# A change to a kernel

A Trainium2 kernel in Tile. Each change is traced through the code before it is run; then its result is given, and at the end why.

## The inputs

From the reference program:

~~~python
D_MODEL = 1024
BATCH = 1
SEQ = 512
DEPTH = 2
DEC_BATCH = 8
DEC_SEQ = 4
PAST_LEN = 4096
PAGE_SIZE = 128
N_BRANCH = 4
MIX_W = D_MODEL // N_BRANCH
POOL_WINDOWS = (2, 4, 8, 16)
POOL_GROUPS = len(POOL_WINDOWS)
POOL_GW = MIX_W // POOL_GROUPS
POOL_PAST = max(POOL_WINDOWS) - 1
RET_HEADS = 4
RET_DK = MIX_W // RET_HEADS
RET_DV = MIX_W // RET_HEADS
RET_CHUNK = 128
ROPE_BASE = 10000.0
SC_WIDTH = 3
RWKV_HEADS = 4
RWKV_HD = MIX_W // RWKV_HEADS
LORA_W = 64
LORA_A = 64
LORA_G = 128
RWKV_COLS = 3 * MIX_W + LORA_W + LORA_A + LORA_G
D_FF = 2816
FFN_WIDTH = 3
NORM_EPS = 1e-6
GN_EPS = 1e-6
RWKV_LN_EPS = 64e-5
L2_EPS = 1e-12
COL_POOL = 0
COL_RET = COL_POOL + MIX_W
COL_SC = COL_RET + 4 * MIX_W
COL_RWKV = COL_SC + 3 * MIX_W
COL_GATE = COL_RWKV + RWKV_COLS
IN_COLS = COL_GATE + N_BRANCH * D_MODEL
kernel_name = 'hybrid_pool_ret_sconv_rwkv7_step'
~~~

The reference program's inputs, by name, type and shape:

~~~text
x_prompt: float32 [1, 512, 1024]
x_sample: float32 [8, 4, 1024]
c_prompt: float32 [1, 1024]
c_sample: float32 [8, 1024]
state_pool: float32 [2, 8, 15, 256]
state_ret: float32 [2, 8, 4, 64, 64]
state_sconv: float32 [2, 8, 2, 256]
state_shift: float32 [2, 8, 1024]
state_wkv: float32 [2, 8, 4, 64, 64]
state_ffn: float32 [2, 8, 2, 5632]
w_ada: float32 [2, 1024, 6144]
b_ada: float32 [2, 6144]
norm1_g: float32 [2, 1024]
norm2_g: float32 [2, 1024]
w_in: float32 [2, 1024, 7168]
pool_w: float32 [2, 4, 64, 64]
pool_scale: float32 [2, 256]
sc_w: float32 [2, 3, 256]
rw_mu: float32 [2, 1024]
rw_w0: float32 [2, 256]
rw_w_lora: float32 [2, 64, 256]
rw_a0: float32 [2, 256]
rw_a_lora: float32 [2, 64, 256]
rw_g_lora: float32 [2, 128, 256]
rw_k_k: float32 [2, 256]
rw_k_a: float32 [2, 256]
rw_r_k: float32 [2, 4, 64]
rw_ln_g: float32 [2, 256]
rw_ln_b: float32 [2, 256]
w_br: float32 [2, 4, 256, 1024]
w_out: float32 [2, 1024, 1024]
w_up: float32 [2, 1024, 5632]
ffn_w: float32 [2, 3, 5632]
w_down: float32 [2, 2816, 1024]
final_g: float32 [1024]
~~~

## The kernel

This version passes the check below. Parts that the changes do not touch are left out, as marked.

~~~python
import math
from contextlib import ExitStack
import numpy as np
import concourse.bass as bass
import concourse.tile as tile
from concourse import mybir
from concourse._compat import with_exitstack
F32 = mybir.dt.float32
F32R = mybir.dt.float32r
AF = mybir.ActivationFunctionType
ALU = mybir.AluOpType
MUL, ADD, SUB, MAX = ALU.mult, ALU.add, ALU.subtract, ALU.max
D = 1024
SEQ = 512
NB = 8
DT = 4
TOK = SEQ + NB * DT
HALF = TOK // 2
PAST_LEN = 4096
D_FF = 2816
NU = 138
KAPPA = -math.exp(-0.5)
RW_UNITS = [22, 23, 18, 19, 16, 17, 20, 21]
SC_UNITS = [10, 14, 12, 11, 15, 13]
PO_UNITS = [0, 1]
RET_UNITS = [2, 4, 6, 8, 3, 5, 7, 9]
FFN_PARTS = [(0, 8), (8, 12), (12, 18), (18, 22)]
C_IDENT, C_ONES, C_BONES, C_TRI, C_TRS, C_MSK, C_MSS, C_RETM, C_RETS, C_MST, C_BM, C_INVC, C_INVW, C_G512, C_G4, C_STK = (
    0, 128, 256, 416, 672, 736, 800, 864, 992, 1024, 1056, 1064, 1094, 1096, 1098, 384)
NCST = 1100
P_G1, P_G2, P_BADA, P_PSC, P_SCW, P_MU, P_A0, P_KK, P_KA, P_RK, P_LNG, P_LNB, P_FFW, P_FG = (
    0, 8, 16, 64, 66, 72, 80, 82, 84, 86, 88, 90, 92, 224)
NPAR = 232
@with_exitstack
def tile_hybrid_step(ctx: ExitStack, tc: tile.TileContext, io: dict):
    nc = tc.nc
    V, S, G, PE = nc.vector, nc.scalar, nc.gpsimd, nc.tensor
    L = io["wst"].shape[0]
    cnt = [0]
    def nm(s):
        cnt[0] += 1
        return f"{s}_{cnt[0]}"
    base = ctx.enter_context(tc.tile_pool(name="base", bufs=1))
    parp = ctx.enter_context(tc.tile_pool(name="parp", bufs=2))
    t4p = ctx.enter_context(tc.tile_pool(name="t4p", bufs=13))
    zrp = ctx.enter_context(tc.tile_pool(name="zrp", bufs=10))
    wp = ctx.enter_context(tc.tile_pool(name="wp", bufs=4))
    drp = ctx.enter_context(tc.tile_pool(name="drp", bufs=2, space=bass.MemoryType.DRAM))
    psd = ctx.enter_context(tc.tile_pool(name="psd", bufs=3, space=bass.MemoryType.PSUM))
    psm = ctx.enter_context(tc.tile_pool(name="psm", bufs=5, space=bass.MemoryType.PSUM))
    def T4(dt=F32, w=(4, TOK)):
        return t4p.tile([128, *w], dt, tag="t4", name=nm("t4"))
    def ZR(n=562, dt=F32):
        return zrp.tile([128, n], dt, tag="zr", name=nm("zr"))
    def PM():
        return psm.tile([128, 512], F32, tag="m", name=nm("pm"))
    def PD():
        return psd.tile([128, 512], F32, tag="d", name=nm("pd"))
    def smp(ap):
        return ap.rearrange("p (b t) -> p b t", t=DT)
    sc = base.tile([128, 8, 32], F32, name="sc")
    S.dma_start(sc, io["ct"])
    cst = base.tile([128, NCST], F32, name="cst")
    S.dma_start(cst[:, 0:C_TRI], io["cst"][:, 0:C_TRI])
    ident = cst[:, C_IDENT:C_IDENT + 128]
    ones = cst[:, C_ONES:C_ONES + 128]
    bones = cst[:, C_BONES:C_BONES + 128]
    eps = base.tile([128, 4], F32, name="eps")
    V.memset(eps[:, 0:1], 1e-6 * 2.0 ** -20)
    V.memset(eps[:, 3:4], 1e-6)
    V.memset(eps[:, 1:2], 64e-5)
    V.memset(eps[:, 2:3], 0.0)
    EPS6, EPSL, ZERO = eps[:, 3:4], eps[:, 1:2], eps[:, 2:3]
    pars = []
    for l in range(L):
        pars.append(parp.tile([128, NPAR], F32, tag="par", name=nm("par")))
    S.dma_start(pars[0], io["par"][0])
    wloaded = {}
    extra_pools = {}
    def load_unit(l, u):
        raw = wp.tile([128, 1024], F32, tag="raw", name=nm("raw"), bufs=3)
        nc.sync.dma_start(raw, io["wst"][l, u])
        dst = extra_pools.get((l, u))
        if dst is None:
            hi = wp.tile([128, 1024], F32R, tag="whi", name=nm("whi"))
            lo = wp.tile([128, 1024], F32R, tag="wlo", name=nm("wlo"))
        else:
            hi, lo = dst()
        S.copy(hi, raw)
        V.tensor_tensor(out=lo, in0=raw, in1=hi, op=SUB)
        wloaded[(l, u)] = (hi, lo)
    order = [(l, u) for l in range(L) for u in range(NU)]
    wpos = [0]
    def prefetch(l, u, ahead):
        while wpos[0] < len(order) and wpos[0] <= l * NU + u + ahead:
            load_unit(*order[wpos[0]])
            wpos[0] += 1
    def getw(l, u, ahead=3):
        prefetch(l, u, ahead)
        return wloaded[(l, u)]
    def mm3(ps, w, s, x, first, last):
        hi, lo = w
        a, b = hi[:, s * 128:(s + 1) * 128], lo[:, s * 128:(s + 1) * 128]
        xh, xl = x
        PE.matmul(ps, lhsT=a, rhs=xh, start=first, stop=False)
        PE.matmul(ps, lhsT=a, rhs=xl, start=False, stop=False)
        PE.matmul(ps, lhsT=b, rhs=xh, start=False, stop=last)
    HS = [(0, HALF), (HALF, TOK)]
    def unit(w, s0, xs, half):
        ps = PD()
        c0, c1 = HS[half]
        n = len(xs)
        for k, (xh, xl) in enumerate(xs):
            mm3(ps[:, :HALF], w, s0 + k, (xh[:, c0:c1], xl[:, c0:c1]), k == 0, k == n - 1)
        return ps
    sgc = ZR(256)
    S.activation(sgc, sc.rearrange("p k j -> p (k j)"), AF.Sigmoid)
    V.tensor_tensor(out=sc.rearrange("p k j -> p (k j)"), in0=sc.rearrange("p k j -> p (k j)"), in1=sgc, op=MUL)
    mods = [parp.tile([128, 48, 9], F32, tag="mod", name=nm("mod")) for _ in range(L)]
    scl = [parp.tile([128, 2, 8, 9], F32, tag="scl", name=nm("scl")) for _ in range(L)]
    def scales(l, secs, ks):
        m = mods[l].rearrange("p (s k) j -> p s k j", k=8)
        for i, (q, pg) in enumerate(((1, P_G1), (4, P_G2))):
            if q in secs:
                V.scalar_tensor_tensor(
                    out=scl[l][:, i, ks, :], in0=m[:, q, ks, :], scalar=1.0,
                    in1=pars[l][:, pg:pg + 8][:, ks].unsqueeze(2).broadcast_to([128, ks.stop - ks.start, 9]), op0=ADD, op1=MUL)
# ... lines 128 to 147 left out
    def ada(l, sec, ns, load):
        W = 256 * ns
# ... lines 150 to 162 left out
        for q in range(2 * ns):
            PE.transpose(pt[:, q * 128:(q + 1) * 128], sb[:, q * 128:(q + 1) * 128], ident)
        V.tensor_tensor(
            out=mods[l][:, 8 * sec:8 * sec + 8 * ns, :].rearrange("p (n q) j -> p n q j", q=2 * ns),
# ... lines 167 to 171 left out
    def ada_load(l, sec, ns):
        def f(k):
            if ns == 1:
                t = wp.tile([128, 1024], F32, tag="raw", name=nm("raw"), bufs=3)
            else:
                t = T4(w=(2176,))[:, 0:2048]
            nc.sync.dma_start(t.rearrange("p (s n) -> p s n", s=ns), io["wada"][l, sec:sec + ns, k].rearrange("s p n -> p s n"))
            return t
        return f
    def ada_all(l, secs, ns):
        for q in secs[::ns]:
            yield from ada(l, q, ns, ada_load(l, q, ns))
    def adv(g, n=1):
        for _ in range(n):
            if next(g, StopIteration) is StopIteration:
                return
    bg, ticks = [], [0]
    def tick():
        ticks[0] += 1
        for every, first, g in bg:
            if ticks[0] >= first and ticks[0] % every == 0:
                adv(g)
    def xk(xt, k):
        return xt[k // 4][:, k % 4, :]
    def sum_sq(acc, x):
        sq = ZR(x.shape[1])
        S.activation(sq, x, AF.Square)
        if acc is None:
            return sq
        V.tensor_tensor(out=acc, in0=acc, in1=sq, op=ADD)
        return acc
    def rstd_of(accs):
# ... lines 204 to 213 left out
        for h in range(len(accs)):
            d = rt if h == 0 else ZR(HALF)
            V.tensor_tensor(out=d[0:n, 0:HALF].rearrange("p (i t) -> p i t", i=4),
                            in0=ident[0:n, 0:n].unsqueeze(1).broadcast_to([n, 4, n]),
                            in1=r[:, 4 * h:4 * h + 4].unsqueeze(2).broadcast_to([n, 4, n]), op=MUL)
            ps = PM()
# ... lines 220 to 222 left out
    def modulate(u, k, half, sA, shA, hh):
        c0, c1 = HS[half]
        npc = HALF if half == 0 else SEQ - HALF
        S.activation(u[:, :npc], u[:, :npc], AF.Identity, bias=shA[:, k, 0:1], scale=sA[:, k, 0:1])
        if half == 1:
            us = smp(u[:, npc:HALF])
            V.tensor_tensor(out=us, in0=us, in1=sA[:, k, 1:9].unsqueeze(2).broadcast_to([128, NB, DT]), op=MUL)
            V.tensor_tensor(out=us, in0=us, in1=shA[:, k, 1:9].unsqueeze(2).broadcast_to([128, NB, DT]), op=ADD)
        split_hilo(u, hh[k // 4][:, k % 4, c0:c1], hh[2 + k // 4][:, k % 4, c0:c1])
    def norm_half(xt, half, acc, sA, shA, hh):
        c0, c1 = HS[half]
        rs = rstd_of([acc])[0]
        yield
        for k in range(8):
            u = ZR(HALF)
            V.tensor_tensor(out=u, in0=xk(xt, k)[:, c0:c1], in1=rs, op=MUL)
            modulate(u, k, half, sA, shA, hh)
            yield
    def norm_final(xt, half, acc):
        c0, c1 = HS[half]
        rs = rstd_of([acc])[0]
        yield
        for k in range(8):
            x = xk(xt, k)[:, c0:c1]
            V.scalar_tensor_tensor(out=x, in0=x, scalar=pars[0][:, P_FG + k:P_FG + k + 1], in1=rs, op0=MUL, op1=MUL)
            nc.sync.dma_start(io["o_y"][:, k, c0:c1], x)
            yield
    def both_halves(run, norm):
        ng = None
        for half in range(2):
            acc = None
            for m in range(8):
                acc = sum_sq(acc, run(m, half))
                if ng:
                    adv(ng, 2 if m else 1)
            if ng:
                adv(ng, 100)
            ng = norm(half, acc)
        return ng
    def new_hh():
        return [T4(F32R) for _ in range(4)]
    def ops_of(hh):
        return [(hh[k // 4][:, k % 4, :], hh[2 + k // 4][:, k % 4, :]) for k in range(8)]
    def residual(xt, m, ps, half, gate):
        c0, c1 = HS[half]
        npc = HALF if half == 0 else SEQ - HALF
        x = xk(xt, m)
        V.scalar_tensor_tensor(out=x[:, c0:c0 + npc], in0=ps[:, :npc], scalar=gate[:, m, 0:1], in1=x[:, c0:c0 + npc],
                               op0=MUL, op1=ADD)
        if half == 1:
            t = ZR(32)
            V.tensor_tensor(out=smp(t), in0=smp(ps[:, npc:HALF]),
                            in1=gate[:, m, 1:9].unsqueeze(2).broadcast_to([128, NB, DT]), op=MUL)
            V.tensor_tensor(out=x[:, SEQ:TOK], in0=x[:, SEQ:TOK], in1=t, op=ADD)
        return x[:, c0:c1]
    def par_rows(par):
        return slice(64 * par, 64 * par + 64)
    def kv_rows(par):
        return slice(64, 128) if par == 0 else slice(0, 64)
    def rsqrt_bones(src_halves, n, scale, bias, out, floor=None):
        for c0, c1 in ((0, HALF), (HALF, TOK)):
            ps = PM()
            PE.matmul(ps[:, :HALF], lhsT=bones, rhs=src_halves[:, c0:c1], start=True, stop=True)
            if floor is not None:
                V.tensor_scalar(out=out[:, c0:c1], in0=ps[:, :HALF], scalar1=floor, scalar2=None, op0=MAX)
                S.activation(out[:, c0:c1], out[:, c0:c1], AF.Ln, bias=ZERO)
            else:
                S.activation(out[:, c0:c1], ps[:, :HALF], AF.Ln, bias=bias, scale=scale)
        S.activation(out[:, 0:TOK], out[:, 0:TOK], AF.Exp, scale=-0.5)
    def split_hilo(src, hi, lo):
        S.copy(hi, src)
        V.tensor_tensor(out=lo, in0=src, in1=hi, op=SUB)
    def rwkv(l, za, zb, M, yD):
        par = pars[l]
        kkb = T4()
        lora = M["lora"]
        sgt = T4(w=(2176,))
        th = sgt[:, 0:TOK]
        sig = sgt[:, 640:640 + 1280].rearrange("p (T c) -> p T c", T=5)
        S.activation(th[0:64, :], za[0:64, 0, :], AF.Tanh)
        G.memset(th[64:65, :], 1.0)
        S.activation(za[:, 1, :], za[:, 1, :], AF.Sigmoid)
        yield
        for T in range(5):
            n = 128 if T < 4 else 32
            psu = PM()
            PE.matmul(psu[0:n, 0:256], lhsT=th[0:65, T * 128:T * 128 + n], rhs=lora[0:65, 0:256], start=True, stop=True)
            S.activation(sig[0:n, T, :], psu[0:n, 0:256], AF.Sigmoid)
        yield
        for p in range(2):
            for c0, c1 in HS:
                ps = PM()
                PE.matmul(ps[:, :HALF], lhsT=lora[64:128, 256 + 128 * p:384 + 128 * p], rhs=za[64:128, 0, c0:c1],
                          start=True, stop=True)
                S.activation(kkb[:, 2 + p, c0:c1], ps[:, :HALF], AF.Sigmoid, bias=par[:, P_A0 + p:P_A0 + p + 1])
        yield
        for p in range(2):
            sq = ZR(TOK)
            S.activation(sq, za[:, 2 + p, :], AF.Square, scale=par[:, P_KK + p:P_KK + p + 1])
            rs = ZR(TOK)
            rsqrt_bones(sq, TOK, None, None, rs, floor=1e-24)
            V.scalar_tensor_tensor(out=kkb[:, p, :], in0=za[:, 2 + p, :], scalar=M["nkk"][:, p:p + 1], in1=rs,
                                   op0=MUL, op1=MUL)
        yield
        for p in range(2):
            tmp = ZR(TOK)
            V.tensor_scalar(out=tmp, in0=kkb[:, 2 + p, :], scalar1=par[:, P_KA + p:P_KA + p + 1],
                            scalar2=M["oma"][:, p:p + 1], op0=MUL, op1=ADD)
            V.scalar_tensor_tensor(out=kkb[:, 2 + p, :], in0=kkb[:, p, :], scalar=-1.0, in1=kkb[:, 2 + p, :], op0=MUL, op1=MUL)
            V.tensor_tensor(out=za[:, 2 + p, :], in0=za[:, 2 + p, :], in1=tmp, op=MUL)
        yield
        LG = [T4(w=(17, 2, 64)) for _ in range(2)]
        BK = T4(w=(17, 2, 64))
        dec = M["dec"]
        bks = None
        for T in range(5):
            n = 128 if T < 4 else 32
            nch = n // 32
            t0 = T * 128
            psc = PM()
            for p in range(2):
                if T < 4:
                    rhs = cst[:, C_TRI:C_TRI + 256]
                else:
                    rhs = cst[0:32, C_TRS:C_TRS + 64]
                PE.matmul(psc[:, 2 * n * p:2 * n * (p + 1)], lhsT=sig[0:n, T, 128 * p:128 * p + 128], rhs=rhs,
                          start=True, stop=True)
            pv = psc[:, 0:4 * n].rearrange("p (q x) -> p q x", q=2)
            e1 = ZR(512)
            E = e1[:, 0:2 * n].rearrange("p (q x) -> p q x", q=2)
            Ei = e1[:, 256:256 + 2 * n].rearrange("p (q x) -> p q x", q=2)
            e2 = ZR(256)
            Ep = e2[:, 0:2 * n].rearrange("p (q x) -> p q x", q=2)
            S.activation(Ep, pv[:, :, n:2 * n], AF.Exp)
            S.activation(E, pv[:, :, 0:n], AF.Exp)
            S.activation(Ei, pv[:, :, 0:n], AF.Exp, scale=-1.0)
            if T < 4:
                G.tensor_copy(dec[:, :, 4 * T:4 * T + 4], E[:, :, 31::32])
            else:
                G.tensor_copy(dec[:, :, 16:24], E[:, :, 3::4])
            for q in range(2):
                r = par_rows(q)
                o = LG[q][r, 4 * T:4 * T + nch, :, :].rearrange("r c p t -> r p c t")
                V.tensor_tensor(
                    out=o[:, :, :, 0:32], in0=kkb[r, 0:2, t0:t0 + n].rearrange("r p (c t) -> r p c t", t=32),
                    in1=Ep[r].rearrange("r p (c t) -> r p c t", t=32), op=MUL)
                V.tensor_tensor(
                    out=o[:, :, :, 32:64], in0=zb[r, 0:2, t0:t0 + n].rearrange("r p (c t) -> r p c t", t=32),
                    in1=E[r].rearrange("r p (c t) -> r p c t", t=32), op=MUL)
            bks = ZR(512)
            bkv = bks[:, 0:4 * n].rearrange("p (w q x) -> p w q x", w=2, q=2)
            V.tensor_tensor(out=bkv[:, 0], in0=kkb[:, 2:4, t0:t0 + n], in1=Ei, op=MUL)
            V.tensor_tensor(out=bkv[:, 1], in0=za[:, 2:4, t0:t0 + n], in1=Ei, op=MUL)
            psA = PM()
            psB = PM()
            for c in range(nch):
                for p in range(2):
                    cc = (c * 2 + p) * 64
                    for w in range(2):
                        for q in range(2):
                            r = par_rows(q)
                            r0 = (64 if q == 0 else 0) + 32 * w
                            PE.matmul(psA[r0:r0 + 32, cc:cc + 64], lhsT=bkv[r, w, p, c * 32:c * 32 + 32],
                                      rhs=LG[q][r, 4 * T + c, p, :], start=True, stop=True)
            for c in range(nch):
                for p in range(2):
                    cc = (c * 2 + p) * 64
                    for w in range(2):
                        for q in range(2):
                            r = par_rows(q)
                            r0 = (64 if q == 0 else 0) + 32 * w
                            PE.matmul(psB[r0:r0 + 32, cc:cc + 64], lhsT=bkv[r, w, p, c * 32:c * 32 + 32],
                                      rhs=ident[r, 64 * q:64 * q + 64], start=True, stop=True)
            mc = C_MSK if T < 4 else C_MSS
            for q in range(2):
                r = kv_rows(q)
                V.tensor_tensor(
                    out=LG[q][r, 4 * T:4 * T + nch, :, :].rearrange("r c p t -> r (c p) t"),
                    in0=psA[r, 0:nch * 128].rearrange("r (x t) -> r x t", t=64),
                    in1=cst[r, mc:mc + 64].unsqueeze(1).broadcast_to([64, 2 * nch, 64]), op=MUL)
            S.copy(BK[:, 4 * T:4 * T + nch, :, :].rearrange("r c p t -> r (c p t)"), psB[:, 0:nch * 128])
            yield
        for p in range(2):
            for c0, c1 in HS:
                ps = PM()
                PE.matmul(ps[:, :HALF], lhsT=lora[:, 512 + 128 * p:640 + 128 * p], rhs=za[:, 1, c0:c1], start=True, stop=True)
                S.copy(kkb[:, p, c0:c1], ps[:, :HALF])
            rk = ZR(TOK)
            V.tensor_tensor(out=rk, in0=zb[:, p, :], in1=za[:, 2 + p, :], op=MUL)
            for c0, c1 in HS:
                ps = PM()
                PE.matmul(ps[:, :HALF], lhsT=M["rkb"][:, p, :], rhs=rk[:, c0:c1], start=True, stop=True)
                V.tensor_tensor(out=kkb[:, 2 + p, c0:c1], in0=ps[:, :HALF], in1=zb[:, 2 + p, c0:c1], op=MUL)
        yield
        scr1 = drp.tile([64, 32, 32], F32, tag="scr1", name=nm("scr1"))
        scr2 = drp.tile([64, 16, 2, 32], F32, tag="scr2", name=nm("scr2"))
        for q in range(2):
            r0 = 64 if q == 0 else 0
            for p in range(2):
                nc.sync.dma_start(scr1[(2 * q + p) * 16:(2 * q + p) * 16 + 16].rearrange("c s t -> s c t"),
                                  LG[q][r0:r0 + 32, 0:16, p, 0:32])
        zaf = za.rearrange("p a b -> p (a b)")
        Nb = zaf[:, 0:1024].rearrange("p (s t) -> p s t", t=32)
        X = zaf[:, 1024:1536].rearrange("p (s t) -> p s t", t=32)
        tm = zaf[:, 1536:2048].rearrange("p (s t) -> p s t", t=32)
        nc.sync.dma_start(Nb[0:64], scr1)
        nc.sync.dma_start(Nb[64:128], scr1)
        nc.sync.dma_start(X, io["xinit"])
        psA2 = PM()
        for p in range(2):
            for q in range(2):
                r = par_rows(q)
                r0 = 64 if q == 0 else 0
                PE.matmul(psA2[r0:r0 + 32, 32 * p:32 * p + 32], lhsT=LG[q][r, 16, p, 0:32], rhs=bkv[r, 0, p, 0:32],
                          start=True, stop=True)
        An = ZR(64)
        IA = ZR(64)
        I2 = ZR(64)
        psN = PM()
        XTs = M["xts"]
        for q in range(2):
            r0 = 64 if q == 0 else 0
            rr = slice(r0, r0 + 32)
            V.tensor_tensor(out=An[rr].rearrange("r (p t) -> r p t", p=2), in0=psA2[rr, 0:64].rearrange("r (p t) -> r p t", p=2),
                            in1=cst[rr, C_MST:C_MST + 32].unsqueeze(1).broadcast_to([32, 2, 32]), op=MUL)
            idb = ident[rr, r0:r0 + 32].unsqueeze(1).broadcast_to([32, 2, 32])
            V.tensor_tensor(out=IA[rr].rearrange("r (p t) -> r p t", p=2), in0=An[rr].rearrange("r (p t) -> r p t", p=2),
                            in1=idb, op=ADD)
            for p in range(2):
                PE.matmul(psN[rr, 32 * p:32 * p + 32], lhsT=An[rr, 32 * p:32 * p + 32], rhs=LG[q][rr, 16, p, 0:32],
                          start=True, stop=True)
            V.tensor_tensor(out=I2[rr].rearrange("r (p t) -> r p t", p=2), in0=psN[rr, 0:64].rearrange("r (p t) -> r p t", p=2),
                            in1=idb, op=ADD)
        psX = PM()
        for p in range(2):
            for q in range(2):
                r0 = 64 if q == 0 else 0
                PE.matmul(psX[32 * q:32 * q + 32, 32 * p:32 * p + 32], lhsT=IA[r0:r0 + 32, 32 * p:32 * p + 32],
                          rhs=I2[r0:r0 + 32, 32 * p:32 * p + 32], start=True, stop=True)
        V.tensor_copy(XTs[0:64].rearrange("r p t -> r (p t)"), psX[0:64, 0:64])
        yield
        for s in range(31):
            nq, m = s // 2 + 1, 31 - s
            V.tensor_tensor(out=tm[:, 0:nq, 0:m], in0=X[:, 0:nq, s:s + 1].broadcast_to([128, nq, m]),
                            in1=Nb[:, s:s + 1, s + 1:32].broadcast_to([128, nq, m]), op=MUL)
            V.tensor_tensor(out=X[:, 0:nq, s + 1:32], in0=X[:, 0:nq, s + 1:32], in1=tm[:, 0:nq, 0:m], op=ADD)
            if s in (10, 20):
                yield
        for h in range(2):
            nc.sync.dma_start(scr2[:, :, h, :], X[64 * h:64 * h + 64])
        XT = M["xt"]
        for q in range(2):
            for p in range(2):
                nc.sync.dma_start(
                    XT[32 * q:32 * q + 32, :, p, :],
                    scr2[(2 * q + p) * 16:(2 * q + p) * 16 + 16].rearrange("c s h t -> (s h) c t"))
        yield
        yield
        def newZ(c0, nch):
            Z = [M["pool"].tile([128, 2, 2, 64], F32, tag=f"z{q}", name=nm("z"), bufs=2) for q in range(2)]
            G.memset(Z[0][64:96], 0.0)
            G.memset(Z[1][0:32], 0.0)
            psV = PM()
            for c in range(nch):
                for p in range(2):
                    cc = (c * 2 + p) * 64
                    for q in range(2):
                        r0 = 96 if q == 0 else 32
                        r = par_rows(q)
                        t0 = 32 * (c0 + c)
                        PE.matmul(psV[r0:r0 + 32, cc:cc + 64], lhsT=zb[r, 2 + p, t0:t0 + 32], rhs=ident[r, 64 * q:64 * q + 64],
                                  start=True, stop=True)
            for q in range(2):
                r0 = 96 if q == 0 else 32
                S.copy(Z[q][r0:r0 + 32, 0:nch].rearrange("r c p i -> r (c p i)"), psV[r0:r0 + 32, 0:nch * 128])
            return Z
        def ginv_sa(psG, xt, Zc):
            gs = M["pool"].tile([64, 2, 64], F32, tag="gs", name=nm("gs"), bufs=2)
            S.copy(gs.rearrange("r p i -> r (p i)"), psG[0:64, 0:128])
            psS = PM()
            for p in range(2):
                for q in range(2):
                    r0 = 64 if q == 0 else 0
                    PE.matmul(psS[r0:r0 + 32, 64 * p:64 * p + 64], lhsT=xt(q, p), rhs=gs[32 * q:32 * q + 32, p, :],
                              start=True, stop=True)
            V.tensor_copy(Zc[0][64:96], psS[64:96, 0:128].rearrange("r (p i) -> r p i", p=2))
            S.copy(Zc[1][0:32], psS[0:32, 0:128].rearrange("r (p i) -> r p i", p=2))
        yv = zb[:, 0:2, :]
        Z = newZ(0, 2)
        for q in range(2):
            G.memset(Z[q][par_rows(q), 0], 0.0)
        Pn = None
        for T in range(4):
            psY = PM()
            pY = psY[:, 0:256].rearrange("p (q x) -> p q x", q=2)
            for c in range(4):
# ... lines 519 to 522 left out
                for p in range(2):
                    for q in range(2):
                        PE.matmul(psG[32 * q:32 * q + 32, 64 * p:64 * p + 64], lhsT=LG[q][:, ch, p, 0:32],
                                  rhs=Z[q][:, c % 2, p, :], start=True, stop=True)
                ginv_sa(psG, lambda q, p: XT[32 * q:32 * q + 32, ch, p, :], [Z[0][:, c % 2], Z[1][:, c % 2]])
                psP = PM()
                for p in range(2):
                    for q in range(2):
                        r = kv_rows(q)
                        PE.matmul(psP[par_rows(q), 64 * p:64 * p + 64], lhsT=BK[r, ch, p, :], rhs=Z[q][r, c % 2, p, :],
                                  start=True, stop=True)
                        PE.matmul(pY[par_rows(q), p, 32 * c:32 * c + 32], lhsT=Z[q][:, c % 2, p, :], rhs=LG[q][:, ch, p, 32:64],
                                  start=True, stop=True)
                pP = psP[:, 0:128].rearrange("r (p i) -> r p i", p=2)
                db = dec[:, :, ch:ch + 1].broadcast_to([128, 2, 64])
                Pt = M["pool"].tile([128, 2, 64], F32, tag="pt", name=nm("pt"), bufs=2)
# ... lines 539 to 542 left out
                Pn = M["pool"].tile([128, 2, 64], F32, tag="pn", name=nm("pn"), bufs=2)
                if ch < 15:
                    Zt, cn = (Z, 1) if c % 2 == 0 else (Zn, 0)
                    for q in range(2):
                        r = par_rows(q)
                        V.tensor_tensor(out=Zt[q][r, cn], in0=Pt[r], in1=db[r], op=MUL)
                G.tensor_tensor(out=Pn, in0=Pt, in1=db, op=MUL)
# ... lines 550 to 552 left out
                if c % 2:
                    Z = Zn
# ... lines 555 to 560 left out
        for q in range(2):
            r = par_rows(q)
            for p in range(2):
                for b in range(NB):
                    PE.matmul(g0v[r, p, :, b, :], lhsT=P0[p][r, 64 * b:64 * b + 64],
                              rhs=LG[q][r, 16, p, :].rearrange("r (w b t) -> r w b t", w=2, t=DT)[:, :, b, :],
                              start=True, stop=True)
        g0 = ZR(128)
        S.copy(g0, psG0[:, 0:128])
        g0s = g0.rearrange("r (p w x) -> r p w x", p=2, w=2)
        for q in range(2):
            G.memset(Z[q][par_rows(q), 0], 0.0)
        psG = PM()
        for p in range(2):
            for q in range(2):
                o = psG[32 * q:32 * q + 32, 64 * p:64 * p + 64]
                PE.matmul(o, lhsT=LG[q][:, 16, p, 0:32], rhs=Z[q][:, 0, p, :], start=True, stop=False)
                PE.matmul(o, lhsT=g0s[:, p, 0, :], rhs=ident[:, 64 * q:64 * q + 64], start=False, stop=True)
        ginv_sa(psG, lambda q, p: XTs[32 * q:32 * q + 32, p, :], [Z[0][:, 0], Z[1][:, 0]])
        yield
        psY = PM()
        pY = psY[:, 0:64].rearrange("p (q x) -> p q x", q=2)
        for p in range(2):
            for q in range(2):
                PE.matmul(pY[par_rows(q), p, :], lhsT=Z[q][:, 0, p, :], rhs=LG[q][:, 16, p, 32:64], start=True, stop=True)
        V.tensor_tensor(out=yv[:, :, SEQ:TOK], in0=pY, in1=g0s[:, :, 1, :], op=ADD)
        for p in range(2):
            Zx = ZR(512)
            psX = PM()
            for q in range(2):
                r = kv_rows(q)
                V.tensor_tensor(out=Zx[r].rearrange("r (b i) -> r b i", b=NB),
                                in0=Z[q][r, 0, p, :].unsqueeze(1).broadcast_to([64, NB, 64]),
                                in1=cst[r, C_BM:C_BM + 8].unsqueeze(2).broadcast_to([64, NB, 64]), op=MUL)
                PE.matmul(psX[par_rows(q), :], lhsT=BK[r, 16, p, :], rhs=Zx[r], start=True, stop=True)
            V.tensor_tensor(out=P0[p], in0=psX, in1=P0[p], op=ADD)
            pb = P0[p].rearrange("r (b i) -> r b i", b=NB)
# ... lines 598 to 600 left out
        for p in range(2):
# ... lines 602 to 611 left out
            S.activation(y, y, AF.Identity, bias=par[:, P_LNB + p:P_LNB + p + 1], scale=par[:, P_LNG + p:P_LNG + p + 1])
            V.tensor_tensor(out=y, in0=y, in1=kkb[:, 2 + p, :], op=ADD)
            V.tensor_tensor(out=y, in0=y, in1=kkb[:, p, :], op=MUL)
            if p == 0:
                yD.append(T4(F32R))
            split_hilo(y, yD[0][:, 2 * p, :], yD[0][:, 2 * p + 1, :])
            yield
    def retention(l, p, rt, M, yB):
# ... lines 620 to 623 left out
        Sb = vk[:, 1600:1920].rearrange("d (T e) -> d T e", T=5)
        for src, dst in ((2, vt), (1, kt)):
            ps = PM()
            for T in range(4):
                PE.transpose(ps[:, 128 * T:128 * T + 128], rt[:, src, 128 * T:128 * T + 128], ident)
            S.copy(dst.rearrange("j T e -> j (T e)"), ps)
        sms = []
        for q in range(2):
            r = par_rows(q)
            ps = PM()
            for T in range(4):
# ... lines 635 to 642 left out
        for T in range(4):
            for q in range(2):
                PE.matmul(pst[par_rows(q), 64 * T:64 * T + 64], lhsT=kt[:, T, par_rows(q)], rhs=vt[:, T, par_rows(q)],
                          start=True, stop=True)
        V.tensor_copy(Sb[:, 1], pst[:, 0:64])
        for T in range(1, 4):
# ... lines 649 to 652 left out
        for T in range(4):
            for q in range(2):
                r = par_rows(q)
                oo = psO[r, 128 * T:128 * T + 128]
                PE.matmul(oo, lhsT=vt[:, T, r], rhs=sms[q][:, 128 * T:128 * T + 128], start=True, stop=(T == 0))
# ... lines 658 to 665 left out
        for q in range(2):
            r = par_rows(q)
            PE.matmul(ps[32 * q:32 * q + 32, 0:32], lhsT=rt[r, 1, SEQ:TOK], rhs=rt[r, 0, SEQ:TOK], start=True, stop=True)
            for i, src in enumerate((2, 1)):
                PE.matmul(pv[32 * q:32 * q + 32, 64 * i:64 * i + 64], lhsT=rt[r, src, SEQ:TOK], rhs=ident[r, 64 * q:64 * q + 64],
                          start=True, stop=True)
        sms_s = ZR(32)
        V.tensor_tensor(out=sms_s[0:64], in0=ps[0:64, 0:32], in1=cst[0:64, C_RETS:C_RETS + 32], op=MUL)
# ... lines 674 to 677 left out
        for q in range(2):
            r = par_rows(q)
            PE.matmul(psO2[r, 0:32], lhsT=vks[32 * q:32 * q + 32, 0:64], rhs=sms_s[32 * q:32 * q + 32, :], start=True, stop=True)
            for b in range(NB):
# ... lines 682 to 684 left out
        V.tensor_tensor(out=o[:, SEQ:TOK], in0=psO2[:, 0:32], in1=o[:, SEQ:TOK], op=ADD)
        Vx = ZR(512)
        V.tensor_tensor(out=Vx[0:64].rearrange("r (b e) -> r b e", b=NB),
                        in0=vks[0:64, 0:64].unsqueeze(1).broadcast_to([64, NB, 64]),
                        in1=cst[0:64, C_BM:C_BM + 8].unsqueeze(2).broadcast_to([64, NB, 64]), op=MUL)
        psX = PM()
        for q in range(2):
            rr = slice(32 * q, 32 * q + 32)
            PE.matmul(psX[par_rows(q), :], lhsT=vks[rr, 64:128], rhs=Vx[rr], start=True, stop=True)
        V.tensor_tensor(out=S0, in0=psX, in1=S0, op=ADD)
        S.activation(S0, S0, AF.Copy, scale=cst[:, C_G4 + p:C_G4 + p + 1])
# ... lines 696 to 701 left out
        V.tensor_tensor(out=o, in0=o, in1=rs, op=MUL)
        V.tensor_tensor(out=o, in0=o, in1=rt[:, 3, :], op=MUL)
# ... lines 704 to 707 left out
    def pad_evac(fn, dst, ps, half, pad):
        if half == 0:
            fn(dst[:, pad:pad + HALF], ps[:, :HALF], slice(0, HALF))
        else:
            n = SEQ - HALF
            fn(dst[:, pad + HALF:pad + SEQ], ps[:, :n], slice(HALF, SEQ))
            d = dst[:, pad + SEQ:pad + SEQ + NB * (pad + DT)].rearrange("p (b t) -> p b t", b=NB)
            fn(d[:, :, pad:pad + DT], smp(ps[:, n:HALF]), None)
    def first_units(k):
        xh, xl = hh[k // 4][:, k % 4, :], hh[2 + k // 4][:, k % 4, :]
        for half in range(2):
            c0, c1 = HS[half]
            for i in range(3):
                mm3(ps0[half][i][:, :HALF], wloaded[(0, i)], k, (xh[:, c0:c1], xl[:, c0:c1]), k == 0, k == 7)
    xs_dram = drp.tile([128, 8, TOK], F32, tag="xs", name="xs")
# ... lines 723 to 726 left out
    def raw_first(k):
        raws.append(T4(w=(2176,)))
        nc.sync.dma_start(raws[k][:, 0:2048], io["wada0"][k])
# ... lines 730 to 759 left out
    for l in range(L):
# ... lines 761 to 763 left out
        mp = mctx.enter_context(tc.tile_pool(name=f"mix{l}", bufs=1, reuse_waits="tile"))
        M = {"pool": mp}
        ld = nc.sync if l == 0 else G
        M["lora"] = mp.tile([128, 768], F32, name=nm("lora"))
        ld.dma_start(M["lora"], io["lora"][l])
        pw = mp.tile([128, 2, 128], F32, name=nm("pw"))
        ld.dma_start(pw, io["poolw"][l])
        M["xt"] = mp.tile([64, 16, 2, 32], F32, name=nm("xt"))
        M["xts"] = mp.tile([64, 2, 32], F32, name=nm("xts"))
        M["dec"] = mp.tile([128, 2, 24], F32, name=nm("dec"))
        M["oma"] = mp.tile([128, 2], F32, name=nm("oma"))
        M["rkb"] = mp.tile([128, 2, 128], F32, name=nm("rkb"))
        M["nkk"] = mp.tile([128, 2], F32, name=nm("nkk"))
        G.tensor_scalar(out=M["nkk"], in0=par[:, P_KK:P_KK + 2], scalar1=-1.0, scalar2=None, op0=MUL)
        omm = mp.tile([128, 8], F32, name=nm("omm"))
        spo = mp.tile([128, 2, NB, 15], F32, name=nm("spo"))
        ld.dma_start(spo, io["s_pool"][l])
        ssc = mp.tile([128, 2, NB, 2], F32, name=nm("ssc"))
        ld.dma_start(ssc, io["s_sc"][l])
        ssh = mp.tile([128, 8, NB], F32, name=nm("ssh"))
        ld.dma_start(ssh, io["s_shift"][l])
        osh = mp.tile([128, 8, 9], F32, name=nm("osh"))
        osc = mp.tile([128, 2, 9, 2], F32, name=nm("osc"))
        opo = mp.tile([128, 2, 9, 15], F32, name=nm("opo"))
# ... lines 788 to 791 left out
        hops = ops_of(hh)
        za, zb = T4(), T4()
        zslot = [(za, 0), (za, 1), (za, 2), (za, 3), (zb, 0), (zb, 1), (zb, 2), (zb, 3)]
        zts = {}
        def evac_rw(i, ps, half):
# ... lines 797 to 804 left out
            if half == 1:
# ... lines 806 to 809 left out
                if i == 7:
                    G.dma_start(io["o_shift"][l], osh)
        ui = 0
        if l == 0:
            prefetch(0, 0, 3)
# ... lines 815 to 826 left out
        for i in range(nfirst, 8):
            w = getw(l, i)
            for half in range(2):
                evac_rw(i, unit(w, 0, hops, half), half)
        ui = 8
        yD, yB = [], []
        rw = rwkv(l, za, zb, M, yD)
        adv(rw, 1)
        bg.append((1, 0, rw))
# ... lines 836 to 839 left out
        def conv3(u, wcol):
            cv = ZR(560)
            S.activation(cv, u[:, 0:560], AF.Copy, scale=wcol(0))
            V.scalar_tensor_tensor(out=cv, in0=u[:, 1:561], scalar=wcol(1), in1=cv, op0=MUL, op1=ADD)
            V.scalar_tensor_tensor(out=cv, in0=u[:, 2:562], scalar=wcol(2), in1=cv, op0=MUL, op1=ADD)
            return cv
        for j, uid in enumerate(SC_UNITS):
            w = getw(l, ui)
            p = uid % 2
            kind = ("C", "B", "h")[(uid - 10) // 2]
            for half in range(2):
# ... lines 851 to 856 left out
                elif kind == "h":
# ... lines 858 to 861 left out
                    C = scs["C"]
                    def fn(o, i, sl):
                        cin = C[:, sl] if sl is not None else smp(C[:, SEQ:TOK])
                        V.tensor_tensor(out=o, in0=i, in1=cin, op=MUL)
# ... lines 866 to 870 left out
                else:
# ... lines 872 to 874 left out
                    if half == 1:
# ... lines 876 to 883 left out
                        if p == 1:
                            G.dma_start(io["o_sc"][l], osc)
            ui += 1
            tick()
        acc = []
        mix = None
        def gates(ys, first, last, hooks=()):
            nonlocal ui, mix
            if last:
                mix = new_hh()
# ... lines 894 to 911 left out
            for m in range(8):
                if m % 4 == 0:
                    wb = getw(l, ui, 2)
                    ui += 1
                w = getw(l, ui, 2)
                ui += 1
                gss = []
                for half in range(2):
# ... lines 920 to 932 left out
        mms = []
        for p, uid in enumerate(PO_UNITS):
            w = getw(l, ui)
            ui += 1
            pu = T4(w=(2176,))
            u, b2, b4 = pu[:, 0:679], pu[:, 680:1359], pu[:, 1360:2039]
# ... lines 939 to 955 left out
            for q in range(2):
                r = par_rows(q)
                f = fin[q]
                fs = f[r, 527:679].rearrange("p (b t) -> p b t", b=NB)[:, :, 15:19]
# ... lines 960 to 968 left out
        def pool_linear(p):
            ya = ZR(TOK)
            for half in range(2):
                c0, c1 = HS[half]
                ps = PM()
                PE.matmul(ps[:, :HALF], lhsT=pw[:, p, :], rhs=mms[p][:, c0:c1], start=True, stop=True)
                S.activation(ya[:, c0:c1], ps[:, :HALF], AF.Copy, scale=par[:, P_PSC + p:P_PSC + p + 1])
            split_hilo(ya, yA[:, 2 * p, :], yA[:, 2 * p + 1, :])
        gates(lambda: yA, False, False, [lambda: pool_linear(0), lambda: pool_linear(1)])
        adv(rw, 2)
        rts = {}
        for j, uid in enumerate(RET_UNITS):
            p, kind = j // 4, j % 4
            w = getw(l, ui)
            ui += 1
            if kind == 0:
                rts[p] = T4()
# ... lines 986 to 1012 left out
        def start_second():
            adv(rg0, 100)
            rg = retention(l, 1, rts[1], M, yB)
            bg.append((1, 0, rg))
            rgs.append(rg)
# ... lines 1018 to 1025 left out
        wop = wctx.enter_context(tc.tile_pool(name=f"wo{l}", bufs=1, reuse_waits="tile"))
        def extra(i):
            def f():
                if i < 2:
                    return (wop.tile([128, 1024], F32R, name=nm("woh")), wop.tile([128, 1024], F32R, name=nm("wol")))
                t = T4(F32R, w=(2176,))
                return t[:, 0:1024], t[:, 1024:2048]
            return f
        for i in range(4):
            extra_pools[(l, ui + 4 + i)] = extra(i)
        xt = [T4(), T4()]
        for i in range(2):
            nc.sync.dma_start(xt[i], xsrc[:, 4 * i:4 * i + 4])
        mops = ops_of(mix)
        hh = new_hh()
        ws = [getw(l, ui + m, 0) for m in range(8)]
        ui += 8
        def run_out(m, half):
            x = residual(xt, m, unit(ws[m], 0, mops, half), half, mod[:, 16:24, :])
            if half == 1:
                prefetch(l, ui + m // 2, -1)
            return x
        ng = both_halves(run_out, lambda half, acc: norm_half(xt, half, acc, scl[l][:, 1], mod[:, 24:32, :], hh))
        wctx.close()
        fctx = ExitStack()
        fp = fctx.enter_context(tc.tile_pool(name=f"ffn{l}", bufs=1, reuse_waits="tile"))
        sff = fp.tile([128, 44, NB, 2], F32, name=nm("sff"))
        G.dma_start(sff, io["s_ffn"][l])
        off = fp.tile([128, 44, 9, 2], F32, name=nm("off"))
# ... lines 1055 to 1059 left out
        def evac_up(j, s, ps, half):
            if half == 0:
                u = ZR(562)
                upads[(j, s)] = u
                G.memset(u[:, 0:2], 0.0)
                G.tensor_copy(u[:, 514:562].rearrange("p (b t) -> p b t", b=NB)[:, :, 0:2], sff[:, 22 * s + j])
            u = upads[(j, s)]
            pad_evac(lambda o, i, sl: S.copy(o, i), u, ps, half, 2)
            if half == 1:
                G.tensor_copy(off[:, 22 * s + j], u[:, 512:562].rearrange("p (x t) -> p x t", t=2)[:, 0:25:3, :])
        def finish_up(j):
            cvs = []
            for s in range(2):
                wc = P_FFW + 3 * (22 * s + j)
                cvs.append(conv3(upads.pop((j, s)), lambda t: par[:, wc + t:wc + t + 1]))
            S.activation(cvs[0], cvs[0], AF.Silu)
            pr = ZR(TOK)
            V.tensor_tensor(out=pr[:, 0:SEQ], in0=cvs[0][:, 0:SEQ], in1=cvs[1][:, 0:SEQ], op=MUL)
            sv = [cv[:, 512:560].rearrange("p (b t) -> p b t", t=6)[:, :, 2:6] for cv in cvs]
            V.tensor_tensor(out=smp(pr[:, SEQ:TOK]), in0=sv[0], in1=sv[1], op=MUL)
            if j % 2 == 0:
                acts[j // 2] = T4(F32R)
            a = acts[j // 2]
            split_hilo(pr, a[:, 2 * (j % 2), :], a[:, 2 * (j % 2) + 1, :])
        def up_pairs(js, first=False):
            nonlocal ui
            if first:
                ws = [getw(l, ui + i, 0) for i in range(2 * len(js))]
                for half in range(2):
                    for i, j in enumerate(js):
                        for s in range(2):
                            evac_up(j, s, unit(ws[2 * i + s], 0, hops, half), half)
                            adv(ng, 2 if i or s else 1)
                    adv(ng, 100)
                for j in js:
                    finish_up(j)
                ui += 2 * len(js)
                return
            for j in js:
                for s in range(2):
                    w = getw(l, ui)
                    ui += 1
                    for half in range(2):
                        evac_up(j, s, unit(w, 0, hops, half), half)
                    tick()
                finish_up(j)
        def down(part):
            nonlocal ui
            k0, k1 = FFN_PARTS[part]
            K = k1 - k0
            aops = [(acts[k // 2][:, 2 * (k % 2), :], acts[k // 2][:, 2 * (k % 2) + 1, :]) for k in range(k0, k1)]
            base_u = ui
            ui += K
            def run(m, half):
                ps = PD()
                c0, c1 = HS[half]
                for k in range(K):
                    ti = m * K + k
                    w = getw(l, base_u + ti // 8, 3)
                    xh, xl = aops[k]
                    mm3(ps[:, :HALF], w, ti % 8, (xh[:, c0:c1], xl[:, c0:c1]), k == 0, k == K - 1)
                return residual(xt, m, ps, half, mod[:, 40:48, :])
            if part == 3:
                return run
            for m in range(8):
                for half in range(2):
                    run(m, half)
                tick()
        up_pairs([0, 1], True)
        up_pairs(range(2, 10))
        down(0)
        up_pairs(range(10, 14))
        down(1)
        up_pairs(range(14, 22))
        G.dma_start(io["o_ffn"][l], off)
        down(2)
        for _, _, g in bg:
            adv(g, 100)
        bg.clear()
        if l + 1 < L:
            nxt = new_hh()
            ng = both_halves(
                down(3), lambda half, acc: norm_half(xt, half, acc, scl[l + 1][:, 0], mods[l + 1][:, 0:8, :], nxt))
            for i in range(2):
                nc.sync.dma_start(xs_dram[:, 4 * i:4 * i + 4], xt[i])
            xsrc = xs_dram
            hh = nxt
        else:
            adv(both_halves(down(3), lambda half, acc: norm_final(xt, half, acc)), 100)
        fctx.close()
def _constants():
    c = np.zeros((128, NCST), np.float32)
    i = np.arange(128)
    r = np.arange(128) % 32
    c[:, C_IDENT:C_IDENT + 128] = np.eye(128)
    c[:, C_ONES:C_ONES + 128] = 1.0 / 1024
    c[:, C_BONES:C_BONES + 128] = (i[:, None] // 64 == i[None, :] // 64)
    same = (i[:, None] // 32 == i[None, :] // 32)
    c[:, C_TRI:C_TRI + 128] = KAPPA * (same & (i[:, None] <= i[None, :]))
    c[:, C_TRI + 128:C_TRI + 256] = KAPPA * (same & (i[:, None] < i[None, :]))
    j = np.arange(32)
    same4 = (j[:, None] // 4 == j[None, :] // 4)
    c[:32, C_TRS:C_TRS + 32] = KAPPA * (same4 & (j[:, None] <= j[None, :]))
    c[:32, C_TRS + 32:C_TRS + 64] = KAPPA * (same4 & (j[:, None] < j[None, :]))
    c[:, C_MSK:C_MSK + 32] = r[:, None] < j[None, :]
    c[:, C_MSK + 32:C_MSK + 64] = r[:, None] <= j[None, :]
    s4 = (r[:, None] // 4 == j[None, :] // 4)
    c[:, C_MSS:C_MSS + 32] = s4 & (r[:, None] < j[None, :])
    c[:, C_MSS + 32:C_MSS + 64] = s4 & (r[:, None] <= j[None, :])
    c[:, C_RETM:C_RETM + 128] = i[:, None] <= i[None, :]
    c[:, C_RETS:C_RETS + 32] = s4 & (r[:, None] <= j[None, :])
    c[:, C_MST:C_MST + 32] = s4 & (r[:, None] > j[None, :])
    c[:, C_BM:C_BM + 8] = (r[:, None] // 4 == np.arange(8)[None, :])
    w = np.array([[2, 8], [4, 16]])[i // 64]
    for p in range(2):
        c[:, C_INVC + 15 * p:C_INVC + 15 * p + 15] = 1.0 / np.minimum(w[:, p:p + 1], np.arange(15)[None, :] + 1)
    c[:, C_INVW:C_INVW + 2] = 1.0 / w
    h = np.arange(4, dtype=np.float64)
    lg = np.log1p(-(2.0 ** (-5.0 - h)))
    for p in range(2):
        hp = 2 * p + i // 64
        c[:, C_G512 + p] = np.exp(lg[hp] * SEQ)
        c[:, C_G4 + p] = np.exp(lg[hp] * DT)
    c[:, C_STK:C_STK + 32] = r[:, None] == np.arange(32)[None, :]
    xinit = np.zeros((128, 16, 32), np.float32)
    for par in range(2):
        for q in range(16):
            xinit[64 * par:64 * par + 64, q, 2 * q + par] = 1.0
    half = 32
    inv = np.float32(10000.0) ** (-np.arange(half, dtype=np.float32) / np.float32(half))
    pos = np.concatenate([np.arange(SEQ), np.tile(PAST_LEN + np.arange(DT), NB)]).astype(np.float32)
    idx = np.concatenate([np.arange(SEQ), np.tile(np.arange(DT), NB)]).astype(np.float64)
    ang = (pos[None, :] * inv.astype(np.float32)[:, None]).astype(np.float32).astype(np.float64)
    cosv, sinv = np.cos(ang), np.sin(ang)
    d = i % 64
    cos = cosv[d % 32]
    sin = np.where(d[:, None] < 32, -1.0, 1.0) * sinv[d % 32]
    rope = np.zeros((4, 128, 2, TOK), np.float32)
    for p in range(2):
        g = lg[2 * p + i // 64][:, None]
        dq = np.exp(g * (idx + 1.0)[None, :])
        dk = np.exp(-g * (idx + 1.0)[None, :]) * 64.0 ** -0.5
        for kind, dd in ((0, dq), (1, dk)):
            rope[2 * kind + p, :, 0] = cos * dd
            rope[2 * kind + p, :, 1] = sin * dd
    return c, xinit, rope
def _tiles(w):
    k, m = w.shape
    return w.reshape(k // 128, 128, m // 128, 128).transpose(2, 0, 1, 3)
def _units(t):
    t = t.reshape(-1, 8, 128, 128)
    return t.transpose(0, 2, 1, 3).reshape(-1, 128, 1024)
def _stream(w_in, w_br, w_out, w_up, w_down):
    ti = _tiles(w_in)
    tb = [_tiles(w_br[n]) for n in range(4)]
    out = [_units(ti[RW_UNITS + SC_UNITS])]
    def branch(n):
        for h in range(0, 8, 4):
            out.append(_units(np.ascontiguousarray(tb[n][h:h + 4])))
            out.append(_units(ti[24 + 8 * n + h:28 + 8 * n + h]))
# ... lines 1220 to 1228 left out
    def up(a, b):
        out.append(_units(tu[[x for j in range(a, b) for x in (j, 22 + j)]]))
    def down(part):
        a, b = FFN_PARTS[part]
        out.append(_units(np.ascontiguousarray(td[:, a:b])))
    up(0, 10)
# ... lines 1235 to 1241 left out
def _cols(v, n):
    return v.reshape(n, 128).T
def _pack(a):
    L = a["w_in"].shape[0]
# ... lines 1246 to 1292 left out
def _outs(L):
    return {"o_y": (128, 8, TOK), "o_pool": (L, 128, 2, 9, 15), "o_ret_p": (L, 128, 2, 64), "o_ret_s": (L, 128, 2, 512),
            "o_sc": (L, 128, 2, 9, 2), "o_shift": (L, 128, 8, 9), "o_wkv_p": (L, 128, 2, 64), "o_wkv_s": (L, 128, 2, 512),
            "o_ffn": (L, 128, 44, 9, 2)}
# ... lines 1297 to 1311 left out
def kernel(**inputs):
# ... lines 1313 to 1315 left out
    L = a["w_in"].shape[0]
# ... lines 1317 to 1319 left out
    for name, v in arrays.items():
        feed[f"in_{name}"] = np.ascontiguousarray(v)
        io[name] = nc.dram_tensor(f"in_{name}", v.shape, mybir.dt.from_np(v.dtype), kind="ExternalInput").ap()
    outs = _outs(L)
    for name, shape in outs.items():
        io[name] = nc.dram_tensor(name, shape, F32, kind="ExternalOutput").ap()
# ... lines 1326 to 1330 left out
~~~

## The check

Each version is built for the chip and then run in the instruction-level simulator with its race detector on. The run must end, and the outputs must be finite and agree with the reference within bounds. A version can fail by a data race, a semaphore race, a deadlock, NaN or inf, wrong values, a read of memory that it has not written, or a refusal by the build. The simulator fills memory that was never written with NaN and refuses most reads of bytes that still belong to an earlier tile. Tile gives a tile its slot at its first write; tiles of one tag take their slots in the order in which the code first writes them, while other ready work may be reordered; a deadlock over slots is found when the kernel is built. The race detector takes semaphore waits and drains, with what follows from them, as order. Queue order serves between TensorE's matmuls and transposes, except in the row-tile case below; on another engine it does not order a compute instruction's write after an earlier compute instruction's read, whatever the distance. It also counts as data races, when nothing orders them, two engines on one PSUM bank and 32-partition quadrant, reads included; two matmuls from different row tiles of one tiling mode into one bank and quadrant; and two Pool instructions in which different Q7 cores both read or both write the same 16 partitions, the cores being counted from each operand's start partition. A wait on an engine's compute instruction covers its earlier compute instructions. Most reads of SBUF or PSUM bytes last written under another tensor's name are refused, padding included.

## Change 1, to the kernel above

~~~diff
--- before.py
+++ after.py
@@ -24,7 +24,7 @@
 SC_UNITS = [10, 14, 12, 11, 15, 13]
 PO_UNITS = [0, 1]
 RET_UNITS = [2, 4, 6, 8, 3, 5, 7, 9]
-FFN_PARTS = [(0, 8), (8, 12), (12, 18), (18, 22)]
+FFN_PARTS = [(0, 8), (8, 12), (12, 16), (16, 22)]
 C_IDENT, C_ONES, C_BONES, C_TRI, C_TRS, C_MSK, C_MSS, C_RETM, C_RETS, C_MST, C_BM, C_INVC, C_INVW, C_G512, C_G4, C_STK = (
     0, 128, 256, 416, 672, 736, 800, 864, 992, 1024, 1056, 1064, 1094, 1096, 1098, 384)
 NCST = 1100
@@ -378,21 +378,17 @@
             for c in range(nch):
                 for p in range(2):
                     cc = (c * 2 + p) * 64
-                    for w in range(2):
-                        for q in range(2):
-                            r = par_rows(q)
-                            r0 = (64 if q == 0 else 0) + 32 * w
-                            PE.matmul(psA[r0:r0 + 32, cc:cc + 64], lhsT=bkv[r, w, p, c * 32:c * 32 + 32],
-                                      rhs=LG[q][r, 4 * T + c, p, :], start=True, stop=True)
+                    for q in range(2):
+                        r = par_rows(q)
+                        PE.matmul(psA[kv_rows(q), cc:cc + 64], lhsT=bkv[r, :, p, c * 32:c * 32 + 32],
+                                  rhs=LG[q][r, 4 * T + c, p, :], start=True, stop=True)
             for c in range(nch):
                 for p in range(2):
                     cc = (c * 2 + p) * 64
-                    for w in range(2):
-                        for q in range(2):
-                            r = par_rows(q)
-                            r0 = (64 if q == 0 else 0) + 32 * w
-                            PE.matmul(psB[r0:r0 + 32, cc:cc + 64], lhsT=bkv[r, w, p, c * 32:c * 32 + 32],
-                                      rhs=ident[r, 64 * q:64 * q + 64], start=True, stop=True)
+                    for q in range(2):
+                        r = par_rows(q)
+                        PE.matmul(psB[kv_rows(q), cc:cc + 64], lhsT=bkv[r, :, p, c * 32:c * 32 + 32],
+                                  rhs=ident[r, 64 * q:64 * q + 64], start=True, stop=True)
             mc = C_MSK if T < 4 else C_MSS
             for q in range(2):
                 r = kv_rows(q)
~~~

### Trace

1. Hunks in order.
 - `FFN_PARTS`: part 2 shrinks from 6 to 4 blocks (12..15) and part 3 grows from 4 to 6 (16..21). This touches the streamed weight units (tags `raw`, `whi`, `wlo` of `wp`), `acts` tiles (tag `t4`), and the loops of `down`.
 - psA loop: the `w` loop is folded into the stationary operand `bkv[r, :, p, ...]`, with output `psA[kv_rows(q), cc:cc+64]`.
 - psB loop: the same fold against `ident`.

2. psA fold, layout. `bkv` is `bks[:, 0:4*n]` viewed as (w q x). For T < 4, n = 128, so w steps 256 elements, p steps 128, and x is unit step. `bkv[r, :, p, c*32:c*32+32]` is [64, 2, 32], so stationary column 32w+t holds w, t. Does this land where the old code put it? Old rows for q = 0 were 64+32w, that is 64..95 and 96..127. `kv_rows(0)` is 64..127, so column 32w+t lands on row 64+32w+t. For q = 1 both give 0..63. For T = 4, n = 32, w steps 64, and c = 0 only, so the columns match again.

3. Legality and banks of the fold. The output is 64 partitions by 64 fp32, starting at partition 64 or 0, and the contraction uses 64 rows starting at 0 or 64. Partitions come from dim 0 alone and later dims are element steps; the Trainium skill states exactly this of an operand, and the extra dim here is such a step (256, well inside 16 bits). It also gives PE access patterns more than one free dim (the DoubleRow 3D form). Do two row tiles meet in one bank and quadrant? q = 0 reads rows 0..63 and writes quadrants 2 and 3; q = 1 reads rows 64..127 and writes quadrants 0 and 1. The quadrants are disjoint, as before. Every matmul is a single `start=True, stop=True` write, so clearing bits of the bank costs no partial sum. The readers are unchanged: `psA[r, 0:nch * 128]` with r = `kv_rows(q)` and `psB[:, 0:nch*128]` read only written rows and columns. This closes on `kv_rows`.

4. psB: the same operand with `rhs=ident[r, 64*q:64*q+64]`, a 64 by 64 identity. The result row 32w+t is the transposed bkv column, as before. Nothing is open.

5. `FFN_PARTS`, data side. `k0` = 12 and 16 are even, so `acts[k // 2]` pairs do not straddle parts. Part 2 needs acts 6 and 7; part 3 needs 8, 9, 10, all made by `up_pairs(range(14, 22))` before `down(2)`. On the host, `down(part)` packs `td[:, a:b]` by the same constant: 8·K tiles, hence K units of 8 tiles. That is 4 units then 6, the same total of 10 as 6 + 4, so `NU` = 138 stands. The order of the calls in `_stream` is in left-out lines; the total does not depend on it.

6. `t4` slots in part 3: `xt` 2, acts 3, `nxt` 4 = 9 of 13. The old `hh` had its last read in `up_pairs(range(14, 22))`. No shortage there.

7. Part 2 with K = 4. `for m ... for half` runs both halves of an m together, so ti = 4m+k rises over 0..31 and the unit ti // 8 goes 0, 0, 1, 1, ... 3. Each unit is finished with before the next unit is needed. The window of 4 slots (`wp` has `bufs=4`, used by `whi` and `wlo`) suits `ahead` = 3.

8. Part 3 has another loop order. `if part == 3: return run`, and `both_halves` does `for half in range(2): ... for m in range(8): acc = sum_sq(acc, run(m, half))`. So all m of half 0 run, then all m of half 1, and each half walks all units. With K = 6, ti = 6m+k covers 0..47, units U+0..U+5 (U = `base_u`). Half 1, m = 0 calls `getw(l, base_u + 0, 3)`, whose `prefetch` does nothing because `wpos` is past it, and returns the old `wloaded[(l, U)]`. Does that tile still hold its slot?

9. Slots. `extra_pools` is printed as filled only for `(l, ui + 4 + i)` of the output projection, so `load_unit` takes `whi` and `wlo` from `wp`, 4 slots each, for these units. With K = 4 before, U..U+3 filled exactly the 4 slots and stayed through both halves; next-layer units requested behind them were not needed by any matmul of part 3, so their writes could wait. With K = 6 there are six tiles, each read in both halves.
 - Half 0, m = 0: ti 0..5, unit U.
 - m = 1: ti 6, 7 on U, then 8..11 on U+1; the first request of U+1 with `ahead` 3 asks for U+4.
 - m = 5: ti 30, 31 on U+3, ti 32..35 on U+4.
 - m = 6: ti 36..39 on U+4, 40, 41 on U+5. m = 7: U+5.

10. Who frees a slot for U+4? A tile's release depends on all its accessors. U is read by half 1, m = 0 and 1; U+1 by half 1, m = 1 and 2; U+2 and U+3 later in half 1. So none of the four slots is free before matmuls of half 1 have run, and `S.copy(hi, raw)` for U+4, its first write, must wait for them.

11. Could half 1 be scheduled ahead of half 0's tail? Each `run` takes a `PD()` tile, tag `d`. Tiles of one tag are first written in code order. The `PD` of half 0, m = 6 is first written by ti = 36, which needs U+4. The `PD` of half 1, m = 0 is first written after it. So half 1's matmuls wait for m = 6, m = 6 waits for U+4, U+4 waits for the release of U..U+3, and that waits for half 1. The cycle is closed on every schedule.

12. Could it appear instead as a read of another tile's bytes? That would need U's slot to be given away before the half 1 read, but the release counts that traced read, so the slot is held. The cycle comes first, in layer 0, while the kernel is being built.

13. Weighing. The fold in psA and psB closes on identical row and column maps. The resplit makes part 3 keep six weight units across two half passes with four slots. The forecast is a slot deadlock found when the kernel is built. The small remaining doubt is a builder refusal of the 3D stationary operand, for which no printed line or rule speaks.

Verdict before the run: it deadlocks (chance of passing: 3 in 100).

### Result

The version was refused by the build.

~~~text
AssertionError: matmul: the stationary operand (lhsT) lowers to [[512, 64], [256, 2], [1, 32]], which must be a [K, M] pattern with exactly one free dimension (got 3 dims including the partition dim); slice or rearrange lhsT so its free dims merge (the compiler back end: "RHS AP can only have one free dimension")
  line 883, in tile_hybrid_step: tick()
  line 193, in tick: adv(g)
  line 186, in adv: if next(g, StopIteration) is StopIteration:
  line 383, in rwkv: PE.matmul(psA[kv_rows(q), cc:cc + 64], lhsT=bkv[r, :, p, c * 32:c * 32 + 32],
~~~

## Trying a fix

The build refuses `lhsT=bkv[r, :, p, c * 32:c * 32 + 32]` because it lowers to `[[512, 64], [256, 2], [1, 32]]`. For n = 128, w steps 2n = 256 elements, so w and the 32 tokens cannot merge into the one free dimension of a stationary operand. Folding the `w` loop set this off, and the psB line repeats it. A repair that keeps the fold can put both w blocks of one pair and chunk side by side, 64 elements in a row; `bks` is written chunk by chunk for that, and the `psA2` reader follows. The refusal also stopped the build before the fault of steps 9 to 11: part 3 rereads six weight units with four slots. Its fifth and sixth units go to `t4` slots through `extra`, since 9 of 13 are in use there.

~~~diff
--- before.py
+++ after.py
@@ -371,7 +371,10 @@
                     in1=E[r].rearrange("r p (c t) -> r p c t", t=32), op=MUL)
             bks = ZR(512)
-            bkv = bks[:, 0:4 * n].rearrange("p (w q x) -> p w q x", w=2, q=2)
-            V.tensor_tensor(out=bkv[:, 0], in0=kkb[:, 2:4, t0:t0 + n], in1=Ei, op=MUL)
-            V.tensor_tensor(out=bkv[:, 1], in0=za[:, 2:4, t0:t0 + n], in1=Ei, op=MUL)
+            bkv = bks[:, 0:4 * n].rearrange("p (q c y) -> p q c y", q=2, y=64)
+            Eic = Ei.rearrange("p q (c t) -> p q c t", t=32)
+            V.tensor_tensor(out=bkv[:, :, :, 0:32], in0=kkb[:, 2:4, t0:t0 + n].rearrange("p q (c t) -> p q c t", t=32),
+                            in1=Eic, op=MUL)
+            V.tensor_tensor(out=bkv[:, :, :, 32:64], in0=za[:, 2:4, t0:t0 + n].rearrange("p q (c t) -> p q c t", t=32),
+                            in1=Eic, op=MUL)
             psA = PM()
             psB = PM()
@@ -381,5 +384,5 @@
                     for q in range(2):
                         r = par_rows(q)
-                        PE.matmul(psA[kv_rows(q), cc:cc + 64], lhsT=bkv[r, :, p, c * 32:c * 32 + 32],
+                        PE.matmul(psA[kv_rows(q), cc:cc + 64], lhsT=bkv[r, p, c, :],
                                   rhs=LG[q][r, 4 * T + c, p, :], start=True, stop=True)
             for c in range(nch):
@@ -388,5 +391,5 @@
                     for q in range(2):
                         r = par_rows(q)
-                        PE.matmul(psB[kv_rows(q), cc:cc + 64], lhsT=bkv[r, :, p, c * 32:c * 32 + 32],
+                        PE.matmul(psB[kv_rows(q), cc:cc + 64], lhsT=bkv[r, p, c, :],
                                   rhs=ident[r, 64 * q:64 * q + 64], start=True, stop=True)
             mc = C_MSK if T < 4 else C_MSS
@@ -430,5 +433,5 @@
                 r = par_rows(q)
                 r0 = 64 if q == 0 else 0
-                PE.matmul(psA2[r0:r0 + 32, 32 * p:32 * p + 32], lhsT=LG[q][r, 16, p, 0:32], rhs=bkv[r, 0, p, 0:32],
+                PE.matmul(psA2[r0:r0 + 32, 32 * p:32 * p + 32], lhsT=LG[q][r, 16, p, 0:32], rhs=bkv[r, p, 0, 0:32],
                           start=True, stop=True)
         An = ZR(64)
@@ -1106,4 +1109,7 @@
             aops = [(acts[k // 2][:, 2 * (k % 2), :], acts[k // 2][:, 2 * (k % 2) + 1, :]) for k in range(k0, k1)]
             base_u = ui
+            if part == 3:
+                for i in range(4, K):
+                    extra_pools[(l, base_u + i)] = extra(i)
             ui += K
             def run(m, half):
~~~

Each stationary operand becomes one run of 64 elements, with column 32w+t as before. `down(2)` requests only as far as the third unit of part 3, so the new `extra_pools` entries come in time. Part 3 then holds xt 2, acts 3, nxt 4 and weights 2, that is 11 of 13 `t4` slots, and four units in `wp`. The remaining risk is a use of `bkv` or a live `t4` tile in left-out lines; a pass is likely. Chance of passing: 88 in 100.

The patched version passed the check.

The pass confirms that a stationary operand of 64 consecutive elements builds, and that the fold in psA and psB and the 4 and 6 split hold; it was not run on a chip. Both parts of the change stay. No build ever reached the slot cycle, and no run took out the `extra_pools` lines alone, so the need for them rests on steps 9 to 11. They take two of the `t4` slots left free in part 3.

## Why change 1 failed

The message gives the deciding rule for a plain matmul like this one: the stationary operand must be a [K, M] pattern with one free dimension. Before the change each matmul took one w, so its operand was 32 elements at unit step, which met the rule.

The slot cycle has a rule too: a tile keeps its slot until its last traced reader has run, and tiles of one tag are first written in code order. Before the change four units filled four slots.

On a chip. The build refuses this version, so no program exists and nothing reaches a chip.

The trace in hindsight. Step 3 went wrong. It wrote that the Trainium skill also "gives PE access patterns more than one free dim (the DoubleRow 3D form)" and accepted the operand on that ground, carrying a special FP8 mode's form over to a plain matmul. That later dims are element steps says how an address is read, not how many dims lhsT may have. Step 2 already had the steps 256 and 1, enough to see that they do not merge. Step 4 repeated the error for psB. Step 13 set the refusal aside as a small doubt, so its forecast and the verdict, a slot deadlock, were wrong about what stops this version.

Steps 8 to 11 argue a second fault, which no run reached because the build stopped earlier, in `rwkv`. The patched version places the fifth and sixth units of part 3 in `t4` tiles, which breaks that cycle; its pass agrees with the finding but does not prove it. Step 6's count of 9 `t4` tiles becomes 11 of 13 there.

To carry over. When a change gives a plain matmul's lhsT (not the DoubleRow form) a new slice or view, as a fold of two matmuls into one does, write the operand's [step, count] list and check that its free dims merge into one: for dims whose counts exceed one, the outer step must equal inner step times inner count.
